# A change to a kernel

A Trainium2 kernel in Tile. Each change is traced through the code before it is run; then its result is given, and at the end why.

## The inputs

From the reference program:

~~~python
D_MODEL = 1024
BATCH = 1
SEQ = 1024
DEPTH = 1
A_HEADS = 8
A_HEAD_DIM = 64
A_WIDTH = A_HEADS * A_HEAD_DIM
IDX_HEADS = 16
IDX_DIM = 32
TOPK_MAX = 256
QBLK = 128
REL_BUCKETS = 32
REL_MAX_DIST = 128
G_HEADS = 4
G_DK = 64
G_DV = 128
G_KW = G_HEADS * G_DK
G_VW = G_HEADS * G_DV
G_RANK = 16
G_TAU = 16.0
G_CHUNK = 64
N_GROUPS = 4
EXPERTS_PER_GROUP = 8
N_EXPERTS = N_GROUPS * EXPERTS_PER_GROUP
EXPERT_TOP_K = 2
D_EXPERT = 256
DN_ALPHA = (2.0 * DEPTH) ** 0.25
DN_BETA = (8.0 * DEPTH) ** -0.25
LN_EPS = 1e-5
SPLIT_SIZES = (A_WIDTH, A_WIDTH, A_WIDTH, IDX_HEADS * IDX_DIM, IDX_DIM, IDX_HEADS,
               G_KW, G_KW, G_VW, G_VW, G_RANK, D_MODEL, D_MODEL)
VALUE_SEGMENTS = (2, 8)
SPLIT_OFFSETS = tuple(int(v) for v in np.cumsum(SPLIT_SIZES)[:-1])
D_IN_PROJ = int(sum(SPLIT_SIZES))
kernel_name = "hybrid_dsa_gla_hmoe_deepnorm_adaln"
~~~

The reference program's inputs, by name, type and shape:

~~~text
x: float32 [1, 1024, 1024]
c: float32 [1, 1024]
rel_bias: float32 [32, 8]
w_ada: float32 [1, 1024, 6144]
b_ada: float32 [1, 6144]
w_in: float32 [1, 1024, 5696]
gla_w_gate: float32 [1, 16, 256]
gla_b_gate: float32 [1, 256]
gla_norm_g: float32 [1, 512]
w_branch_a: float32 [1, 512, 1024]
w_branch_b: float32 [1, 512, 1024]
w_out: float32 [1, 1024, 1024]
ln1_g: float32 [1, 1024]
ln1_b: float32 [1, 1024]
w_router_group: float32 [1, 1024, 4]
b_router_group: float32 [1, 4]
w_router_expert: float32 [1, 1024, 32]
b_router_expert: float32 [1, 32]
w_exp_gate: float32 [1, 32, 1024, 256]
w_exp_up: float32 [1, 32, 1024, 256]
w_exp_down: float32 [1, 32, 256, 1024]
ln2_g: float32 [1, 1024]
ln2_b: float32 [1, 1024]
~~~

## The kernel

This version passes the check below. Parts that the changes do not touch are left out, as marked.

~~~python
import math
from contextlib import ExitStack
import numpy as np
import concourse.bass as bass
import concourse.tile as tile
from concourse import mybir
from concourse._compat import with_exitstack
F32 = mybir.dt.float32
F32R = mybir.dt.float32r
BF = mybir.dt.bfloat16
I32 = mybir.dt.int32
U32 = mybir.dt.uint32
AF = mybir.ActivationFunctionType
OP = mybir.AluOpType
AX = mybir.AxisListType
PSUM = bass.MemoryType.PSUM
DRAM = bass.MemoryType.DRAM
D = 1024
S = 1024
NT = S // 128
KT = D // 128
# ... lines 22 to 30 left out
EBUF = 4
NX = 3
NG0 = 4
NG1 = 2
STK_K = 1.5
STK_W = 4.5
STK_M = 3.5
IDXF = 1.25
TKF = 1.03
TKO = 0.05
# ... lines 41 to 62 stand in the diff
STK_0 = 0.0
# ... lines 64 to 74 stand in the diff
TOPK = 256
BIG = -1.0e30
OFF_AQ, OFF_AK, OFF_AV, OFF_IQ, OFF_IK = 0, 512, 1024, 1536, 2048
OFF_GQ, OFF_GK, OFF_GV, OFF_GR, OFF_GLR = 2096, 2352, 2608, 3120, 3632
OFF_GA, OFF_GB = 3648, 4672
N_IN = 5696
def _bucket_onehot():
    d = np.arange(384) - 128
    dist = np.maximum(d, 0)
    df = np.maximum(dist, 1).astype(np.float32)
# ... lines 85 to 91 left out
def block_kernel(ctx, tc, A, out, dbg=None, stop=99):
# ... lines 93 to 95 left out
    ALL = {ET.PE, ET.Activation, ET.DVE, ET.Pool}
    V, SC, PE, GP, SY = nc.vector, nc.scalar, nc.tensor, nc.gpsimd, nc.sync
    const = ctx.enter_context(tc.tile_pool(name="const", bufs=1))
    dram = ctx.enter_context(tc.tile_pool(name="dram", bufs=1, space=DRAM))
    small = ctx.enter_context(tc.tile_pool(name="small", bufs=4))
    jp = const.tile([128, 128], I32, name="jp")
    GP.iota(jp, pattern=[[1, 128]], base=0, channel_multiplier=-1)
    ident = const.tile([128, 128], F32, name="ident")
    V.tensor_scalar(ident, jp, 0.0, None, op0=OP.is_equal)
# ... lines 105 to 108 left out
    def mm3(ps, ah, al, bh, bl, first, last):
        PE.matmul(ps, ah, bh, start=first, stop=False)
        PE.matmul(ps, ah, bl, start=False, stop=False)
        PE.matmul(ps, al, bh, start=False, stop=last)
    def rstd_of(mv, n, name):
        r = small.tile([128, n], F32, name=name)
        GP.tensor_tensor(r, mv, epsc[:, :n], op=OP.add)
        r2 = small.tile([128, n], F32, name=name + "p")
        GP.tensor_tensor(r2, r, mhalf[:, :n], op=OP.pow)
        return r2
# ... lines 119 to 129 left out
    wp = phase1.enter_context(tc.tile_pool(name="w", bufs=2))
    w_in = A["w_in"][0]
    def unit_load(cols):
        n = sum(c for _, c in cols)
        raw = wp.tile([128, KT, 256], F32, name="raw", bufs=1)[:, :, :n]
        o = 0
        for c0, c in cols:
            SY.dma_start(raw[:, :, o:o + c], w_in[:, c0:c0 + c].rearrange("(k p) n -> p k n", p=128))
            o += c
        return raw
    def load_unit(cols):
        raw = unit_load(cols)
        n = raw.shape[2]
        hi = wp.tile([128, KT, 256], F32R, name="whi")[:, :, :n]
        lo = wp.tile([128, KT, 256], F32R, name="wlo")[:, :, :n]
        for k in range(0, KT, 2):
            SC.activation(hi[:, k:k + 2], raw[:, k:k + 2], AF.Copy)
            GP.tensor_tensor(lo[:, k:k + 2], raw[:, k:k + 2], hi[:, k:k + 2].bitcast(F32), op=OP.subtract)
        return hi, lo
    vstk = ExitStack()
    crep = vstk.enter_context(tc.tile_pool(name="cr", bufs=1, side="right")).tile([128, KT, 32], F32, name="crep")
    def ada_bias(g, pool):
        bb = pool.tile([128, 512], F32, name=f"bada{g}", bufs=1)
        for j in range(4):
            c0 = g * 2048 + j * 512
            SC.dma_start(bb[32 * j:32 * j + 32], A["b_ada"][0:1, c0:c0 + 512].to_broadcast([32, 512]))
        return bb
    def ada_step(g, k, ps, pool, bufs):
        for i in range(2):
# ... lines 159 to 161 left out
            for q in range(2):
                j = 2 * i + q
                PE.matmul(ps[32 * j:32 * j + 32], crep[:, k, :], w[:, q * 512:(q + 1) * 512],
# ... lines 165 to 169 left out
    def begin(key, w, m, half, pool):
        ps = begun[key, half] = pool.tile([128, 512], F32, name="pj")[:m]
        sl = slice(half * 512, half * 512 + 512)
        for k in range(4):
            mm3(ps, w[0][:, k, :m], w[1][:, k, :m], hTh[k][:, sl], hTl[k][:, sl], k == 0, False)
    with tc.tile_pool(name="st0", bufs=1) as s0, tc.tile_pool(name="st0w", bufs=2) as s0w, \
            tc.tile_pool(name="st0p", bufs=1, space=PSUM) as pp, \
            tc.tile_pool(name="st0t", bufs=2, space=PSUM) as pt:
# ... lines 178 to 180 left out
        for f in range(2):
            bb = s0.tile([128, 256], F32, name=f"bada{f}")
            for j in range(4):
                c0 = j // 2 * 1024 + f * 512 + j % 2 * 256
                SC.dma_start(bb[32 * j:32 * j + 32], A["b_ada"][0:1, c0:c0 + 256].to_broadcast([32, 256]))
            bb0.append(bb)
        sg = s0.tile([128, KT], F32, name="sg")
        SC.activation(sg, cc, AF.Sigmoid)
        V.tensor_tensor(cc, cc, sg, op=OP.mult)
        V.tensor_copy(crep, cc[:, :, None].to_broadcast([128, KT, 32]))
        xs = [s0.tile([128, D], F32, name=f"x{t}") for t in range(NT)]
# ... lines 192 to 197 left out
        def part(f, k):
            w = s0w.tile([128, 2, 512], F32, name="wada", bufs=SWB)
            SY.dma_start(w, A["w_ada"][0, k * 128:(k + 1) * 128, :2 * D].rearrange(
                "p (j f n) -> p j f n", j=2, f=2)[:, :, f])
            for j in range(4):
                PE.matmul(aps0[f][32 * j:32 * j + 32], crep[:, k, :],
                          w[:, j // 2, j % 2 * 256:j % 2 * 256 + 256], start=(k == 0), stop=(k == KT - 1),
                          tile_position=(0, 32 * j), skip_group_check=True)
        def normal(half):
            for t in range(half * 4, half * 4 + 4):
                mv = stats1024(xs[t], "x0")
                r = rstd_of(mv[:, 1:2], 1, "r0")
                V.tensor_scalar(xs[t], xs[t], mv[:, 0:1], r, op0=OP.subtract, op1=OP.mult)
        def transposed(half, k):
            tp = pt.tile([128, 512], F32, name="tp")
            for q in range(4):
                PE.transpose(tp[:, q * 128:(q + 1) * 128], xs[half * 4 + q][:, k * 128:(k + 1) * 128], ident)
            SC.activation(xT[k][:, half * 512:half * 512 + 512], tp, AF.Copy)
        def columns(f):
            V.tensor_tensor(bb0[f], aps0[f], bb0[f], op=OP.add)
            cps = pt.tile([128, 512], F32, name="tp")[:, :256].rearrange("p (b j) -> p b j", b=2)
            for b in range(2):
                PE.transpose(cps[:, b, :], bb0[f][:, b * 128:(b + 1) * 128], ident)
            k = slice(4 * f, 4 * f + 4)
            V.tensor_copy(ccol[:, 0, k].rearrange("p (q b) -> p b q", b=2), cps[:, :, 0:64:32])
            V.tensor_scalar(ccol[:, 1, k].rearrange("p (q b) -> p b q", b=2), cps[:, :, 64:128:32], 1.0, None, op0=OP.add)
        def modulated0(half, k):
            sl = slice(half * 512, half * 512 + 512)
            x_ = xT[k][:, sl]
            V.tensor_scalar(x_, x_, ccol[:, 1, k:k + 1], ccol[:, 0, k:k + 1], op0=OP.mult, op1=OP.add)
            SC.activation(hTh[k][:, sl], x_, AF.Copy)
            (GP if k in SGP else V).tensor_tensor(hTl[k][:, sl], x_, hTh[k][:, sl].bitcast(F32), op=OP.subtract)
# ... lines 230 to 280 left out
    def start(gen, delay=0.0):
        streams.append([gen, now[0] + delay])
# ... lines 283 to 296 left out
    dgate = dram.tile([2 * D, S], F32, name="dgate")
    dada = dram.tile([4, D], F32, name="dada")
    def feat_group(w, m0, m, half, key=None):
        ps = begun.pop((key, half), None)
# ... lines 301 to 303 left out
        sl = slice(half * 512, half * 512 + 512)
        for k in range(k0, KT):
            mm3(ps, w[0][:, k, m0:m0 + m], w[1][:, k, m0:m0 + m], hTh[k][:, sl], hTl[k][:, sl],
# ... lines 307 to 309 left out
    def tok_group(w, t):
        ps = pj.tile([128, 512], F32, name="pj")[:, :256]
        sl = slice(t * 128, t * 128 + 128)
        for k in range(KT):
            mm3(ps, hTh[k][:, sl], hTl[k][:, sl], w[0][:, k], w[1][:, k], k == 0, k == KT - 1)
# ... lines 315 to 321 left out
    ixw = idxs.enter_context(tc.tile_pool(name="ixw", side="right", bufs=2))
    ixr = idxs.enter_context(tc.tile_pool(name="ixr", side="right", bufs=3))
    iks = ix1.tile([128, S], F32R, name="iks")
    def stack_load(src, rows):
        raw = ixw.tile([128, S], F32, name="sraw")
        SY.dma_start(raw, bass.AP(tensor=src.tensor, offset=src.offset, ap=[[0, 128 // rows], [S, rows], [1, S]]))
        return raw
    def high_low(dst, raw, low):
        SC.activation(dst, raw, AF.Copy)
        for r in low:
            GP.tensor_tensor(dst[r], raw[r], dst[r].bitcast(F32), op=OP.subtract)
    LOW64, LOW0 = slice(64, 128), slice(0, 64)
    stacks, written, heads = {}, {}, [0]
    ipp = []
    def first_unit(w):
        for half in range(2):
            ps, sl = feat_group(w, 0, 64, half, "k")
            SC.activation(c0T[:, sl], ps, AF.Copy)
        SY.dma_start(diq[512:544], c0T[0:32])
        written["k"] = now[0]
    def stack_work():
        raw = stack_load(diq[512:544], 32)
        yield STK_0
        for half in range(2):
            ps = ipp[0].tile([128, S], F32, name="ips")[:, :512].rearrange("p (t c) -> p t c", c=128)
            for q in range(4):
                t = half * 4 + q
                PE.transpose(ps[:, q, :64], c0T[:, t * 128:(t + 1) * 128], ident[:64, :64])
# ... lines 350 to 352 left out
        high_low(iks, raw, (slice(32, 64), slice(96, 128)))
# ... lines 354 to 366 left out
    def iq_tile(w, m):
        f_ = ixw.tile([128, S], F32, name="iqf")
        for half in range(2):
            ps, sl = feat_group(w, (m % 2) * 128, 128, half, "q" if m == 0 else None)
            SC.activation(f_[:, sl], ps, AF.Copy)
        SY.dma_start(diq[m * 128:(m + 1) * 128], f_)
        written[m] = now[0]
        if m == 0:
            pjx.close()
            ipp.append(idxs.enter_context(tc.tile_pool(name="ipp", bufs=3, space=PSUM)))
            start(stack_work())
    def idx_work():
        for h in range(IH):
            while (h, "s") not in written or now[0] < written[h, "s"] + 2.6:
                yield 0.6
            for i in range(NT):
                n = (i + 1) * 128
                ps = ipp[0].tile([128, S], F32, name="ips")[:, :n]
                for c in range(0, n, 512):
                    e = min(c + 512, n)
                    PE.matmul(ps[:, c:e], stacks[h][:, i * 128:(i + 1) * 128], iks[:, c:e], start=True, stop=True)
# ... lines 388 to 399 left out
    def topk_work():
# ... lines 401 to 406 left out
        for r in range(TOPK // 8):
            for two in zip(order_[::2], order_[1::2]):
                m8 = [small.tile([128, 8], F32, name="m8", bufs=8) for _ in two]
# ... lines 410 to 430 left out
    def open_gla():
        gl1 = gl["1"] = glx.enter_context(tc.tile_pool(name="gl1", bufs=1, side="right"))
# ... lines 433 to 439 left out
        SY.dma_start(gl["ng"], A["gla_norm_g"][0:1].to_broadcast([128, 512]))
# ... lines 441 to 444 left out
        V.tensor_scalar(mi, jp, 0, None, op0=OP.is_ge)
        V.memset(mi[0:64, 64:128], 0)
        gl["attT"] = []
        for i in range(2):
            a = gl1.tile([128, 2, 128], F32, name=f"attT{i}")
            GP.memset(a, 0.0)
            gl["attT"].append(a)
    def gla_unit_a(p, w):
        gl1 = gl["1"]
        q_ = gl1.tile([128, S], F32, name="gq")
        k_ = gl1.tile([128, S], F32, name="gk")
        for half in range(2):
            ps, sl = feat_group(w, 0, 128, half)
            SC.activation(q_[:, sl], ps, AF.Copy, scale=0.125)
# ... lines 459 to 463 left out
    def decays(p):
        gl1, bg, wg = gl["1"], gl["bg"], gl["wg"]
        q_, k_ = GL[p]["qrel"], GL[p]["kst"]
        b_ = gl1.tile([128, S], F32, name="gb")
# ... lines 468 to 478 left out
        SC.activation(e_, e_, AF.Exp, scale=-1.0)
        yield 1.0
        SC.activation(e_, e_, AF.Ln, bias=1.0)
        yield 1.5
        GP.tensor_tensor(lg, lg, e_, op=OP.subtract)
# ... lines 484 to 490 left out
        SC.activation(e_, b_, AF.Exp, scale=1.0 / 16)
# ... lines 492 to 495 left out
        GP.tensor_tensor(qin, q_, e_, op=OP.mult)
        SC.activation(b_, lg, AF.Exp, scale=-1.0 / 16)
        yield 2.3
        GP.tensor_tensor(q_, q_, b_, op=OP.mult)
        SC.activation(lg, lg, AF.Exp, scale=1.0 / 16)
        yield 2.3
        GP.tensor_tensor(k_, k_, lg, op=OP.mult)
# ... lines 503 to 519 left out
    def gla_work(p):
        g, gpp, glw, attT = GL[p], gl["p"], gl["w"], gl["attT"]
        def scores_(t):
# ... lines 523 to 531 left out
            at = attT[t % 2]
# ... lines 533 to 589 left out
        for t in range(NT):
            kt, at = nx
# ... lines 592 to 633 left out
    def rel_bias(tb):
        with tc.tile_pool(name="bset", bufs=1, side="right") as bs, tc.tile_pool(name="bpp", bufs=2, space=PSUM) as bp:
# ... lines 636 to 663 left out
    def load_pair(p, wait):
        pool = AP_[p % 2]
        def raw(src):
# ... lines 667 to 674 left out
        GP.tensor_tensor(kl, kr, kh.bitcast(F32), op=OP.subtract)
# ... lines 676 to 686 left out
    def convert(cols, dst):
        raw = unit_load(cols)
# ... lines 689 to 691 left out
        hi = wp.tile([128, KT, 256], F32R, name="whi")[:, :, :n]
        lo = wp.tile([128, KT, 256], F32R, name="wlo")[:, :, :n]
# ... lines 694 to 703 left out
        for _ in range(NG0):
# ... lines 705 to 727 left out
    for f, a, cols in todo_:
# ... lines 729 to 735 left out
        elif f == "values":
            finish(gl["steps"])
            bias = open_values()
# ... lines 739 to 766 left out
    wbp = ostk.enter_context(tc.tile_pool(name="wbp", bufs=2))
    def load_branch(src, f):
        raw = wbp.tile([128, 4, 128], F32, name="raw", bufs=2)
        SY.dma_start(raw, A[src][0][:, f * 128:(f + 1) * 128].rearrange("(k p) n -> p k n", p=128))
        hi = wbp.tile([128, 4, 128], F32R, name="whi")
        lo = wbp.tile([128, 4, 128], F32R, name="wlo")
        SC.activation(hi, raw, AF.Copy)
        GP.tensor_tensor(lo, raw, hi.bitcast(F32), op=OP.subtract)
        return hi, lo
# ... lines 776 to 779 left out
    def scores(p, s, i):
# ... lines 781 to 783 left out
        r = slice(64 * s, 64 * s + 64)
        tk = slice(i * 128, i * 128 + 128)
# ... lines 786 to 791 left out
        for c, e in [(0, n)] if n <= 512 else [(0, min(f, 512)), (min(f, 512), n)]:
            ps = app.tile([128, 512], F32, name="asp", bufs=ASB)[:, :e - c]
            PE.matmul(ps, qs[:, tk], kd[:, c:e], start=True, stop=False)
            PE.matmul(ps, qs[r, tk], kl[r, c:e], start=False, stop=True)
            for a, z in ((c, min(e, f)), (max(c, f), e)):
                if a < z:
                    V.tensor_tensor_reduce(P[:, a:z], ps[:, a - c:z - c], acc[i][:, a:z] if z <= f else mb[:, a - f:z - f],
                                           -0.125, mx[:, o - 1:o] if o else 3.0e38, op0=OP.add, op1=OP.min,
                                           accum_out=mx[:, o:o + 1])
                    o += 1
        SC.activation(P, P, AF.Exp, bias=mx[:, o - 1:o], scale=-1.0, accum_out=mx[:, 3:4])
# ... lines 803 to 806 left out
    def pv(p, u, P):
        o = app.tile([128, 256], F32, name="aop", bufs=1)
        nj = 2 * u + 2
        for j in range(nj):
            js = slice(j * 128, j * 128 + 128)
# ... lines 812 to 814 left out
            for s in range(2):
                if c0 == 0:
                    PE.transpose(tp[:, s, :128], P[s][0][:, js], ident)
                PE.transpose(tp[:, s, 128:], P[s][1][:, js], ident)
# ... lines 819 to 821 left out
            else:
                SC.activation(th[:, :, c0:], tp[:, :, c0:], AF.Copy)
            for s in range(2):
                h = 2 * p + s
                PE.matmul(o[64 * s:64 * s + 64, c0:], vc[:, j, h * 64:(h + 1) * 64], th[:, s, c0:],
                          start=(j == 0), stop=(j == nj - 1), skip_group_check=True)
        sl = slice(u * 256, u * 256 + 256)
        SC.activation(oah[p][:, sl], o, AF.Copy)
        V.tensor_tensor(oal[p][:, sl], o, oah[p][:, sl].bitcast(F32), op=OP.subtract)
    def ada_late():
        for g in (1, 2):
# ... lines 833 to 840 left out
            SY.dma_start(dada[2 * g - 2:2 * g].rearrange("r (j n) -> (r j) n", j=2), bb[::32])
    def branch_b(pool):
        todo = [(half, f) for half in range(2) for f in range(8)]
        w = load_branch("w_branch_b", 0)
        for i, (half, f) in enumerate(todo):
            sl = slice(half * 512, half * 512 + 512)
            if f == 0:
                oh, ol = [], []
                for k in range(4):
                    r = aq1.tile([128, 1024], F32, name="wada", bufs=2)[:, :512]
                    SY.dma_start(r, dob[k * 128:(k + 1) * 128, sl])
                    oh.append(pool.tile([128, 512], F32R, name=f"obh{k}"))
                    ol.append(pool.tile([128, 512], F32R, name=f"obl{k}"))
                    SC.activation(oh[k], r, AF.Copy)
                    V.tensor_tensor(ol[k], r, oh[k].bitcast(F32), op=OP.subtract)
            wn = load_branch("w_branch_b", (f + 1) % 8) if i < 15 else None
            rows_ = slice(D + f * 128, D + (f + 1) * 128)
            gb = pool.tile([128, 512], F32, name="gb", bufs=2)
            SY.dma_start(gb, dgate[rows_, sl])
            ps = app.tile([128, 512], F32, name="adaps", bufs=1)
            for k in range(4):
                mm3(ps, w[0][:, k], w[1][:, k], oh[k], ol[k], k == 0, k == 3)
            V.tensor_tensor(gb, ps, gb, op=OP.mult)
            SY.dma_start(dgate[rows_, sl], gb)
            w = wn
            yield 1
    fillers.append(ada_late())
    pend = None
    for p in range(4):
        for u in range(4):
# ... lines 871 to 875 left out
            if u == 0 and p < 3:
                for _ in load_pair(p + 1, 0):
                    pass
            if p == 2 and u == 3:
                pump(1e9)
                aq0s.close()
                fillers.append(branch_b(att.enter_context(tc.tile_pool(name="bb", bufs=1, side="right"))))
# ... lines 883 to 885 left out
    if "oa" in dbg:
        with tc.tile_pool(name="dbgp", bufs=2) as dp:
# ... lines 888 to 903 left out
    SY.dma_start(br[:, :4], A["b_router_group"][0:1].to_broadcast([128, 4]))
    SY.dma_start(br[:, 8:], A["b_router_expert"][0:1].to_broadcast([128, 32]))
    dx1 = dram.tile([S, D], F32, name="dx1")
    dh2 = dram.tile([S, D], F32, name="dh2")
    dy = dram.tile([2 * S, D], F32, name="dy")
    rows = {}
    pgs = ExitStack()
    pg = pgs.enter_context(tc.tile_pool(name="pg", bufs=8, side="right"))
    mT0 = [[pg.tile([128, 4, 512], F32R, name="pg") for _ in range(2)] for _ in range(2)]
    mT1 = [pg.tile([128, 2, KT, 128], F32R, name="pg") for _ in range(4)]
    wos = ExitStack()
    wo = wos.enter_context(tc.tile_pool(name="wo", bufs=1, side="right"))
    woh, wol = ([wo.tile([128, KT, 256], F32R, name=f"w{n}{u}") for u in range(4)] for n in ("hi", "lo"))
# ... lines 917 to 924 left out
    with tc.tile_pool(name="bw", bufs=3) as bw:
        gt1 = bw.tile([128, D], F32, name="gt1", bufs=1)
        SC.dma_start(gt1, dada[0:1].to_broadcast([128, D]))
        for f in range(8):
            wn = load_branch("w_branch_a", f + 1) if f < 7 else None
            for half in range(2):
                sl = slice(half * 512, half * 512 + 512)
                ga = bw.tile([128, 512], F32, name="ga")
                SY.dma_start(ga, dgate[f * 128:(f + 1) * 128, sl])
                gb = bw.tile([128, 512], F32, name="gb")
                SY.dma_start(gb, dgate[D + f * 128:D + (f + 1) * 128, sl])
                ps = lpp.tile([128, 512], F32, name="yps", bufs=5)
                for k in range(4):
                    mm3(ps, w[0][:, k], w[1][:, k], oah[k][:, sl], oal[k][:, sl], k == 0, k == 3)
                V.tensor_tensor(ga, ps, ga, op=OP.mult)
                V.tensor_tensor(ga, ga, gb, op=OP.add)
# ... lines 941 to 944 left out
                for g_, mh, ml in parts:
                    SC.activation(mh, g_, AF.Copy)
                    V.tensor_tensor(ml, g_, mh.bitcast(F32), op=OP.subtract)
            w = wn
            u, cs = f // 2, slice((f % 2) * 128, (f % 2) * 128 + 128)
            raw = bw.tile([128, KT, 128], F32, name="raw", bufs=2)
            SY.dma_start(raw, A["w_out"][0][:, f * 128:(f + 1) * 128].rearrange("(k p) n -> p k n", p=128))
            for k in range(0, KT, GTK):
                ks = slice(k, k + GTK)
                (GP if f in GTP else V).tensor_tensor(
                    raw[:, ks], raw[:, ks], gt1[:, None, f * 128:(f + 1) * 128].to_broadcast([128, GTK, 128]), op=OP.mult)
                SC.activation(woh[u][:, ks, cs], raw[:, ks], AF.Copy)
                (GP if f in GTL else V).tensor_tensor(wol[u][:, ks, cs], raw[:, ks], woh[u][:, ks, cs].bitcast(F32),
                                                      op=OP.subtract)
# ... lines 959 to 962 left out
    V.tensor_scalar(upper, jp, 0.0, None, op0=OP.is_gt)
    iota = jp.bitcast(F32)
    GP.iota(iota, pattern=[[1, 128]], base=0, channel_multiplier=0, allow_small_or_imprecise_dtypes=True)
    iog = rtp.tile([128, 4, 8], F32, name="iog")
    GP.iota(iog, pattern=[[1, 4], [0, 8]], base=0, channel_multiplier=0, allow_small_or_imprecise_dtypes=True)
    iog = iog.rearrange("p g e -> p (g e)")
    pid = rtp.tile([128, 2, NT], F32, name="pid")
    GP.iota(pid, pattern=[[S, 2], [128, NT]], base=1, channel_multiplier=1, allow_small_or_imprecise_dtypes=True)
# ... lines 971 to 984 left out
        V.tensor_scalar(sf, tps, 0.0, 4096.0, op0=OP.is_equal, op1=OP.mult)
# ... lines 986 to 990 left out
    rt = [{} for _ in range(NT)]
# ... lines 992 to 1002 left out
        V.tensor_scalar(lm, iog, gid, NEG, op0=OP.not_equal, op1=OP.mult)
# ... lines 1004 to 1012 left out
    def weigh(t):
        L, g8, m8 = (rt[t].pop(n) for n in ("L", "g8", "m8"))
        ng_ = rtw.tile([128, 4], F32, name="rng")
        V.tensor_tensor(ng_[:, 0:1], m8[:, 1:2], m8[:, 0:1], op=OP.subtract)
        V.tensor_tensor(L[:, :4], L[:, :4], g8[:, 0:1].to_broadcast([128, 4]), op=OP.subtract)
        SC.activation(L[:, :4], L[:, :4], AF.Exp, accum_out=ng_[:, 1:2])
# ... lines 1019 to 1022 left out
    def place(t):
        PE.matmul(pos[:, t], upper, Mb[:, t], start=True, stop=False, skip_group_check=True)
        PE.matmul(pos[:, t], ones, run[:, t], start=False, stop=True, skip_group_check=True)
        V.tensor_tensor(run[:, t + 1], run[:, t], Mb[:, t], op=OP.add)
        rt[t].update(P=[], E=[])
        for j in range(2):
            E = rtw.tile([128, NE], F32R, name="rE", bufs=6)
            V.tensor_scalar(E, iota[:, :NE], exf[:, j, t:t + 1], pid[:, j, t:t + 1], op0=OP.is_equal, op1=OP.mult)
            rt[t]["E"].append(E)
        for j in range(2):
            scr = rtw.tile([128, NE], F32, name="rscr")
            V.scalar_tensor_tensor(scr, iota[:, :NE], exf[:, j, t:t + 1], pos[:, t], op0=OP.is_equal, op1=OP.mult,
                                   accum_out=psf[:, j, t:t + 1])
        for j in range(2):
            P = rtw.tile([128, 128], F32R, name="rP", bufs=8)
            V.tensor_scalar(P, iota, psf[:, j, t:t + 1], None, op0=OP.is_equal)
            rt[t]["P"].append(P)
    def slots(t):
        for j in range(2):
            PE.matmul(tps, rt[t]["P"][j], rt[t]["E"][j], start=(t == 0 and j == 0), stop=(t == NT - 1 and j == 1))
    def slot_weights(t):
        for j in range(2):
            E = rtw.tile([128, NE], F32, name="rEg", bufs=6)
            V.tensor_scalar(E, iota[:, :NE], exf[:, j, t:t + 1], gat[:, j, t:t + 1], op0=OP.is_equal, op1=OP.mult)
            PE.matmul(gps, rt[t]["P"][j].bitcast(F32), E, start=(t == 0 and j == 0), stop=(t == NT - 1 and j == 1))
    wg_, wu_, wd_ = A["w_exp_gate"][0], A["w_exp_up"][0], A["w_exp_down"][0]
    pages = [0, None, None]
    def page(pool=None):
        if pool is None:
            i = pages[0] % (NPE + 8 + NEW + NEW2)
            pool = pe if i < NPE else pg if i < NPE + 8 else pages[1] if i < NPE + 8 + NEW else pages[2]
            pages[0] += 1
        return pool.tile([128, 2048], F32, name="pg", bufs=(8 if pool is pg else NPE if pool is pe else NEW if pool is pages[1] else NEW2))
    def fetch(e, i, pool=None):
        def exp_rows(w):
            return w[e] if isinstance(e, int) else w[bass.ds(e, 1)].rearrange("o k n -> (o k) n")
        raw = page(pool)
        if i < 2:
            for q, w in enumerate((wg_, wu_)):
                SY.dma_start(raw[:, q * 1024:(q + 1) * 1024],
                             exp_rows(w).rearrange("(p i k) n -> p i (k n)", i=2, k=4)[:, i])
        else:
            SY.dma_start(raw.rearrange("p (k n) -> p k n", k=2), exp_rows(wd_).rearrange("(k p) n -> p k n", p=128))
        return raw
    raws = {}
    todo = [(0, 0), (0, 1)] + [(e + (i < 2), i) for e in range(NE) for i in range(3) if e + (i < 2) < NE]
    def fetch_next(n):
        for _ in range(min(n, len(todo))):
            raws[todo[0]] = fetch(*todo[0])
            todo.pop(0)
    lw = lws.enter_context(tc.tile_pool(name="lw", bufs=2))
    rtw = lws.enter_context(tc.tile_pool(name="rtw", bufs=2))
    lr = lws.enter_context(tc.tile_pool(name="lr", bufs=1))
    xt_, routes = {}, {}
    def load_x(t):
        xt_[t] = lw.tile([128, D], F32, name="lx", bufs=5)
        SY.dma_start(xt_[t], A["x"][0, t * 128:(t + 1) * 128, :])
    prod, mvs = {}, {}
    def products(t, u, k0=0, k1=KT):
# ... lines 1082 to 1084 left out
        ps = prod[t, half][:, (u % 2) * 256:(u % 2) * 256 + 256]
        for k in range(k0, k1):
# ... lines 1087 to 1090 left out
            mm3(ps, mh, ml, woh[u][:, k], wol[u][:, k], k == 0, k == KT - 1)
    def residual(t, half):
        z, sl = xt_[t], slice(half * 512, half * 512 + 512)
        V.scalar_tensor_tensor(z[:, sl], z[:, sl], ALPHA, prod.pop((t, half)), op0=OP.mult, op1=OP.add)
# ... lines 1095 to 1103 left out
    def normalise(t):
# ... lines 1105 to 1108 left out
        SC.activation(z, z, AF.Identity, bias=nm, scale=r)
    def scaled(t, n):
        GP.tensor_tensor(xt_[t], xt_[t], rows[n], op=OP.mult)
# ... lines 1112 to 1117 left out
    def keep(t, z):
        xa = lw.tile([128, D], F32, name="lxa", bufs=1)
        SC.activation(xa, z, AF.Copy, scale=ALPHA)
        SY.dma_start(dx1[t * 128:(t + 1) * 128], xa)
    def first_norm(t):
        V.tensor_tensor(xt_[t], xt_[t], rows["b1"], op=OP.add)
        second_stats(t)
        keep(t, xt_[t])
    def modulated(t):
        z = xt_[t]
        GP.tensor_tensor(z, z, rows["sh2"], op=OP.add)
        (SC if t == NT - 2 else SY).dma_start(dh2[t * 128:(t + 1) * 128], z)
    def fast_first(t):
        z = xt_[t]
        mv, r = mvs[t]
        V.scalar_tensor_tensor(z, z, mv[:, 0:1], rows["g1"], op0=OP.subtract, op1=OP.mult)
        V.scalar_tensor_tensor(z, z, r, rows["b1"], op0=OP.mult, op1=OP.add)
        second_stats(t)
    def fast_second(t):
        z = xt_[t]
        mv, r = mvs[t]
        h = xt_[t] = lw.tile([128, D], F32, name="lx", bufs=5)
        V.scalar_tensor_tensor(h, z, mv[:, 0:1], rows["sc2"], op0=OP.subtract, op1=OP.mult)
        for half in range(2):
            sl = slice(half * 512, half * 512 + 512)
            V.scalar_tensor_tensor(h[:, sl], h[:, sl], r, rows["sh2"][:, sl], op0=OP.mult, op1=OP.add)
# ... lines 1144 to 1146 left out
    def transposed(t):
        hT = hTs[t] = lw.tile([128, KT, 128], F32, name="lhT", bufs=1)
        for half in range(2):
            tp = lpp.tile([128, 512], F32, name="yps", bufs=5).rearrange("p (q t) -> p q t", q=4)
            for q in range(4):
                k = half * 4 + q
                PE.transpose(tp[:, q], xt_[t][:, k * 128:(k + 1) * 128], ident)
            SC.activation(hT[:, half * 4:half * 4 + 4], tp, AF.Copy)
        xt_.pop(t)
    def logits(t, k0=0, k1=KT):
        hT = hTs[t]
        if t == NT - 1 and k0 == 0:
            pls[t % 2] = lpp.tile([128, 512], F32, name="yps", bufs=5)[:, :40]
# ... lines 1160 to 1175 stand in the diff
    load_x(0)
    load_x(1)
    for n, src in (("g1", A["ln1_g"][0:1]), ("b1", A["ln1_b"][0:1]), ("sc2", dada[2:3]), ("sh2", dada[1:2])):
        rows[n] = lr.tile([128, D], F32, name="row" + n)
        SY.dma_start(rows[n], src.to_broadcast([128, D]))
    W = {}
    ews = ExitStack()
    def gather_x(x, gi):
        GP.indirect_dma_start(out=x, out_offset=None, in_=dh2,
                              in_offset=bass.IndirectOffsetOnAxis(ap=gi, axis=0), bounds_check=S - 1, oob_is_err=False)
# ... lines 1186 to 1237 left out
    parts_.append(ew)
    fetch_next(NEW)
    es1 = ews.enter_context(tc.tile_pool(name="es1", bufs=1, side="right"))
    xg = [es1.tile([128, D], F32, name=f"xg{i}") for i in range(NX)]
# ... lines 1242 to 1244 left out
    W[0, 0] = split(raws.pop((0, 0)), 0, True)
# ... lines 1246 to 1248 left out
    W[0, 1] = split(raws.pop((0, 1)), 1, True)
# ... lines 1250 to 1262 left out
        gather_x(xg[i], gidx[:, i:i + 1])
    for i in range(3):
        weigh(t - 2 + i)
    for i in range(4):
        slot_weights(t - 3 + i)
    V.tensor_copy(gsl[:, :NE], gps)
    PE.matmul(pos[:, NT], ones, run[:, NT], start=True, stop=True, skip_group_check=True)
    V.tensor_copy(cnt, pos[:, NT])
    lws.close()
    es2 = ews.enter_context(tc.tile_pool(name="es2", bufs=1))
# ... lines 1273 to 1280 stand in the diff
        for half in range(2):
            tp = pp.tile([128, 4, 128], F32, name="etp", bufs=2)
            hs = slice(half * 4, half * 4 + 4)
            for q in range(4):
                k = half * 4 + q
                PE.transpose(tp[:, q], x[:, k::KT], ident)
            SC.activation(xh[:, hs], tp, AF.Copy)
            V.tensor_tensor(xl[:, hs], tp, xh[:, hs].bitcast(F32), op=OP.subtract)
            yield xh, xl
# ... lines 1290 to 1298 stand in the diff
        SC.activation(sg, ph[:, :256], AF.Silu)
        V.scalar_tensor_tensor(sg, sg, gcol, ph[:, 256:], op0=OP.mult, op1=OP.mult)
        return sg
    def expert_h(pool, pp, sg):
        tp = pp.tile([128, 2, 128], F32, name="ehp", bufs=1)
        for q in range(2):
            PE.transpose(tp[:, q], sg[:, q * 128:(q + 1) * 128], ident)
        hh = pool.tile([128, 2, 128], F32R, name="ehh", bufs=1)
        hl = pool.tile([128, 2, 128], F32R, name="ehl", bufs=1)
        SC.activation(hh, tp, AF.Copy)
        V.tensor_tensor(hl, tp, hh.bitcast(F32), op=OP.subtract)
        return hh, hl
    def expert_down(xpool, pp, W2, Hs):
        y = xpool.tile([128, D], F32, name="ey", bufs=NEY)
        for half in range(2):
# ... lines 1314 to 1321 stand in the diff
                                     bounds_check=2 * S - 1, oob_is_err=False)
    def load_xa(q):
        t = len(xa)
        a = page(pg).rearrange("p (t n) -> p t n", t=2)
        q.dma_start(a, dx1[t * 128:(t + 2) * 128].rearrange("(t p) n -> p t n", p=128))
        xa.extend([a[:, 0], a[:, 1]])
    blk = rtp.tile([1, 32], I32, name="blk")
    def overflow_tables(bank):
        flat = wr.rearrange("p k n -> p (k n)")
        nb, onef, cb, ex_, scr = (flat[:, i * NE:(i + 1) * NE] for i in range(5))
# ... lines 1332 to 1334 left out
        V.tensor_scalar(nb, cnt, 128.0, None, op0=OP.is_gt)
# ... lines 1336 to 1338 left out
        V.tensor_tensor_scan(cb, onef, nb, 0.0, op0=OP.mult, op1=OP.add)
        V.tensor_tensor(ex_, cb, nb, op=OP.subtract)
        yield
        be = bank[0:1].rearrange("p (o e) -> p o e", e=NE)
        V.tensor_tensor(be, cb[0:1, None, :].to_broadcast([1, NO, NE]), iota[0:1, :NO, None].to_broadcast([1, NO, NE]),
                        op=OP.is_le)
        V.memset(bf, 0.0)
        V.tensor_reduce(bf[:, :NO], be, axis=AX.X, op=OP.add)
# ... lines 1347 to 1351 left out
        V.tensor_scalar(pi, pi, 7, None, op0=OP.arith_shift_right)
        V.tensor_copy(p7, pi)
        V.scalar_tensor_tensor(psf, p7, -128.0, psf, op0=OP.mult, op1=OP.add)
        for t in range(NT):
            for j in range(2):
                V.scalar_tensor_tensor(scr, iota[:, :NE], exf[:, j, t:t + 1], ex_, op0=OP.is_equal, op1=OP.mult,
                                       accum_out=vid[:, j, t:t + 1])
            if t % 2:
                yield
        V.tensor_tensor(vid, vid, p7, op=OP.add)
        V.scalar_tensor_tensor(vid, p7, 0.0, vid, op0=OP.is_gt, op1=OP.mult)
# ... lines 1363 to 1365 left out
        for t in range(NT):
            for j in range(2):
                if last:
                    PE.matmul(sums, *last, start=(t == 0 and j == 1), stop=False)
                P = es2.tile([128, 128], F32, name="oP", bufs=1)
                GP.tensor_scalar(P, iota, psf[:, j, t:t + 1], None, op0=OP.is_equal)
                E = es2.tile([128, 2, NO], F32, name="oE", bufs=1)
# ... lines 1373 to 1377 left out
        PE.matmul(sums, *last, start=False, stop=True)
        slot_rows(sums[:, 0], NE, NO, rtp)
        V.tensor_copy(gsl[:, NE:], sums[:, 1])
    with tc.tile_pool(name="ex", bufs=2) as ex, tc.tile_pool(name="epp", bufs=1, space=PSUM) as epp:
# ... lines 1382 to 1384 left out
        *_, X = expert_x(ex, epp, xg[0])
        gather_x(xg[0], gidx[:, NX:NX + 1])
        fetch_next(FE0)
        def down(e):
            return expert_down(ex, epp, W.pop((e, 2)), Hs)
        def scatter(y, e):
            sc_ = scatter_y(y, sidx[:, e:e + 1])
            for p_ in prev:
                tc.declare_no_dep(sc_.ins, p_.ins, reason="rows of other slots")
            prev.append(sc_)
        for e in range(NE):
            fetch_next(3)
# ... lines 1397 to 1412 stand in the diff
                next(extra, None)
            if e == NE - 4:
# ... lines 1415 to 1426 stand in the diff
    with tc.If(nblk > 0):
# ... lines 1428 to 1434 stand in the diff
                V.tensor_copy(cols[:, 1:2], sidx[:, bass.ds(b + NE, 1)])
                V.tensor_copy(gc, gsl[:, bass.ds(b + NE, 1)])
                gather_x(xg[0], cols[:, 0:1])
                *_, Xo = expert_x(ow, opp, xg[0])
                ph = expert_up(opp, Wo, Xo)
                scatter_y(expert_down(ow, opp, Wo[2], expert_h(es2, opp, expert_act(es2, ph, gc))), cols[:, 1:2])
    ews.close()
    with tc.tile_pool(name="fin", bufs=NT) as fp, tc.tile_pool(name="fpp", bufs=4, space=PSUM) as fpp:
        rr = []
        for t in range(NT):
            r1 = fp.tile([128, D], F32, name="fr1")
# ... lines 1446 to 1453 stand in the diff
        m_, q_, r_, n_ = (st[:, i] for i in range(4))
# ... lines 1455 to 1528 stand in the diff
    return {"bucket_onehot": _bucket_onehot()}
_INS = ['x', 'c', 'rel_bias', 'w_ada', 'b_ada', 'w_in', 'gla_w_gate', 'gla_b_gate', 'gla_norm_g', 'w_branch_a',
        'w_branch_b', 'w_out', 'ln1_g', 'ln1_b', 'w_router_group', 'b_router_group', 'w_router_expert',
        'b_router_expert', 'w_exp_gate', 'w_exp_up', 'w_exp_down', 'ln2_g', 'ln2_b']
def kernel(**inputs):
    import concourse.bacc as _bacc
    import concourse.tile as _tile
    from concourse.bass_utils import run_bass_kernel_spmd as _run
    nc = _bacc.Bacc("TRN2", target_bir_lowering=False, num_devices=1)
# ... lines 1538 to 1544 left out
    out = nc.dram_tensor("out_0_dram", (1, S, D), F32, kind="ExternalOutput").ap()
# ... lines 1546 to 1549 left out
~~~

## The check

Each version is built for the chip and then run in the instruction-level simulator with its race detector on. The run must end, and the outputs must be finite and agree with the reference within bounds. A version can fail by a data race, a semaphore race, a deadlock, NaN or inf, wrong values, a read of memory that it has not written, or a refusal by the build. The simulator fills memory that was never written with NaN and refuses most reads of bytes that still belong to an earlier tile. Tile gives a tile its slot at its first write; tiles of one tag take their slots in the order in which the code first writes them, while other ready work may be reordered; a deadlock over slots is found when the kernel is built.

## Change 1, to the kernel above

~~~diff
--- before.py
+++ after.py
@@ -41,22 +41,18 @@
 PW0 = 7.0
 DVF = 1.2
 GLD = 2.9
-FSC = 2.4
-FSH = 6.0
-FPE = (0, 2, 4, 6)
-FPO = (1, 3)
-FX0 = 3
+FPO = (1, 3, 5)
+FX0 = 4
 NPE = 2
 NEW = 1
-NEW2 = 3
+NEW2 = 1
+RING = 4
 NEY = 3
 KL7 = 5
 GTK = 4
 GTL = (3, 7)
 GTP = (0, 1, 2, 4, 5, 6)
 FET = {0: 2, 4: 2, 5: 3, 6: 1, 7: 2}
-FX1 = 0
-FXA = (1,)
 ADAS = 2
 SGP = (2, 4, 6)
 SW0 = 7
@@ -64,11 +60,10 @@
 SF1 = 4
 SWB = 6
 BBS = (4, 4, 4, 4)
-GDVE = (1, 3, 5, 7)
 DCOPY = (1, 4)
 ASB = 3
 FE1 = 0
-FE0 = 4
+FE0 = 3
 KTR = 0
 EPS = 1e-5
 ALPHA = 2.0 ** 0.25
@@ -1160,16 +1155,23 @@
         for k in range(k0, k1):
             PE.matmul(pls[t % 2], hT[:, k], wr[:, k], start=(k == 0), stop=(k == KT - 1), skip_group_check=True)
     parts_ = []
-    def split(raw, i, lo_pool):
-        pool = parts_[i // 2]
-        hi = pool.tile([128, 2048], F32R, name=f"ehi{i}")
-        lo = pool.tile([128, 2048], F32R, name=f"elo{i}")
+    slot_ = [0]
+    def split(raw, i, lo_pool=False):
+        made = []
         for c in range(2):
-            s_ = slice(c * 1024, c * 1024 + 1024)
-            SC.activation(hi[:, s_], raw[:, s_], AF.Copy)
-            (GP if lo_pool else V).tensor_tensor(lo[:, s_], raw[:, s_], hi[:, s_].bitcast(F32), op=OP.subtract)
-        how = dict(rearrange_str="p (w k n) -> p k w n", w=2, k=4) if i < 2 else dict(rearrange_str="p (k n) -> p k n", k=2)
-        return hi.rearrange(**how), lo.rearrange(**how)
+            n = slot_[0] % (2 * RING)
+            slot_[0] += 1
+            hi, lo = (parts_[n // RING].tile([128, 1024], F32R, name=f"e{x}{n}") for x in ("hi", "lo"))
+            if i < 2:
+                src = raw.rearrange("p (w c n) -> p c w n", w=2, c=2)[:, c]
+                h3, l3 = (x.rearrange("p (w n) -> p w n", w=2) for x in (hi, lo))
+                made += [tuple(x.rearrange("p (w k n) -> p k w n", w=2, k=2)[:, k] for x in (hi, lo)) for k in range(2)]
+            else:
+                src, h3, l3 = raw[:, c * 1024:(c + 1) * 1024], hi, lo
+                made.append((hi, lo))
+            SC.activation(h3, src, AF.Copy)
+            (GP if lo_pool else V).tensor_tensor(l3, src, h3.bitcast(F32), op=OP.subtract)
+        return made
     def on(f, t, *a):
         if 0 <= t < NT:
             f(t, *a)
@@ -1273,8 +1275,6 @@
     parts_.append(ews.enter_context(tc.tile_pool(name="ew1", bufs=1, side="right")))
     if NEW2:
         pages[2] = ews.enter_context(tc.tile_pool(name="ew2", bufs=1, side="right"))
-    rows["gt2"] = es2.tile([128, D], F32, name="rowgt2")
-    SC.dma_start(rows["gt2"], dada[3:4].to_broadcast([128, D]))
     def expert_x(xpool, pp, x):
         xh = xpool.tile([128, KT, 128], F32R, name="xh", bufs=1)
         xl = xpool.tile([128, KT, 128], F32R, name="xl", bufs=1)
@@ -1290,9 +1290,7 @@
     def expert_up(pp, W, X):
         ph = pp.tile([128, 512], F32, name="eph", bufs=2)
         for k in range(KT):
-            wh, wl = W[k // 4]
-            mm3(ph.rearrange("p (w n) -> p w n", w=2), X[0][:, k], X[1][:, k], wh[:, k % 4], wl[:, k % 4],
-                k == 0, k == KT - 1)
+            mm3(ph.rearrange("p (w n) -> p w n", w=2), X[0][:, k], X[1][:, k], *W[k // 4][k % 4], k == 0, k == KT - 1)
         return ph
     def expert_act(pool, ph, gcol):
         sg = pool.tile([128, 256], F32, name="esg", bufs=1)
@@ -1314,8 +1312,8 @@
             ps = pp.tile([128, 512], F32, name="eyp", bufs=2)
             cs = slice(half * 512, half * 512 + 512)
             for k in range(2):
-                mm3(ps, Hs[0][:, k], Hs[1][:, k], W2[0][:, k, cs], W2[1][:, k, cs], k == 0, k == 1)
-            V.tensor_tensor(y[:, cs], ps, rows["gt2"][:, cs], op=OP.mult)
+                mm3(ps, Hs[0][:, k], Hs[1][:, k], *(x[:, cs] for x in W2[k]), k == 0, k == 1)
+            SC.activation(y[:, cs], ps, AF.Copy)
         return y
     def scatter_y(y, si):
         return GP.indirect_dma_start(out=dy, out_offset=bass.IndirectOffsetOnAxis(ap=si, axis=0), in_=y, in_offset=None,
@@ -1397,16 +1395,16 @@
             more = e + 1 < NE
             ph = expert_up(epp, (W.pop((e, 0)), W.pop((e, 1))), X)
             if more:
-                W[e + 1, 0] = split(raws.pop((e + 1, 0)), 0, False)
+                for i in range(2):
+                    W[e + 1, i] = split(raws.pop((e + 1, i)), i)
             sg = expert_act(es2, ph, gsl[:, e:e + 1])
             if more:
                 *_, X = expert_x(ex, epp, xg[(e + 1) % NX])
                 if e + 1 + NX < NE:
                     gather_x(xg[(e + 1) % NX], gidx[:, e + 1 + NX:e + 2 + NX])
-                W[e + 1, 1] = split(raws.pop((e + 1, 1)), 1, False)
             sc_ = down(e - 1) if e > 0 else None
             Hs = expert_h(es2, epp, sg)
-            W[e, 2] = split(raws.pop((e, 2)), 2, False)
+            W[e, 2] = split(raws.pop((e, 2)), 2)
             if e > 0:
                 scatter(sc_, e - 1)
             if e > 1:
@@ -1415,12 +1413,12 @@
                 xa = []
                 for _ in range(FX0):
                     load_xa(SY)
-                gb = page(pg).rearrange("p (t n) -> p t n", t=2)
+                gb, gt2 = (page(pe).rearrange("p (t n) -> p t n", t=2) for _ in range(2))
                 for j, src in enumerate(("ln2_g", "ln2_b")):
                     SY.dma_start(gb[:, j], A[src][0:1].to_broadcast([128, D]))
+                gt2 = gt2[:, 0]
+                SY.dma_start(gt2, dada[3:4].to_broadcast([128, D]))
         scatter(down(NE - 1), NE - 1)
-        for _ in range(FX1):
-            load_xa(GP)
         assert next(extra, None) is None
     order.close()
     nblk = nc.values_load(blk[0:1, NO:NO + 1], min_val=0, max_val=NO - 1)
@@ -1428,7 +1426,7 @@
         with tc.For_i(0, nblk) as b:
             with tc.tile_pool(name="ow", bufs=1) as ow, tc.tile_pool(name="opp", bufs=1, space=PSUM) as opp:
                 ve = nc.values_load(blk[0:1, bass.ds(b, 1)], min_val=0, max_val=NE - 1)
-                Wo = [split(fetch(ve, i, pg), i, False) for i in range(3)]
+                Wo = [split(fetch(ve, i, pg), i) for i in range(3)]
                 cols = wr[:, 7, :2].bitcast(I32)
                 gc = wr[:, 7, 2:3]
                 V.tensor_copy(cols[:, 0:1], gidx[:, bass.ds(b + NE, 1)])
@@ -1446,8 +1444,6 @@
             SY.dma_start(r1, dy[t * 128:(t + 1) * 128])
             r2 = fp.tile([128, D], F32, name="fr2")
             SY.dma_start(r2, dy[S + t * 128:S + (t + 1) * 128])
-            if t in FXA:
-                load_xa(SY)
             rr.append((r1, r2))
         fs = {}
         st = fp.tile([128, 4, NT], F32, name="fst", bufs=1)
@@ -1455,74 +1451,63 @@
         steps = []
         def at(time, f, *a):
             steps.append((time, len(steps), f, a))
-        def add(t, j):
-            if j == 0:
-                fs[t] = fpp.tile([128, D], F32, name="fps")
+        def summed(t, j, x, first):
+            if first:
+                fs[t, j] = fpp.tile([128, D], F32, name="fps")
             for half in range(2):
                 sl = slice(half * 512, half * 512 + 512)
-                PE.matmul(fs[t][:, sl], ident, (xa[t], *rr[t])[j][:, sl], start=(j == 0), stop=(j == 2))
-        def add_first(t):
-            (GP if t in FPO else V).tensor_tensor(rr[t][0], rr[t][0], xa[t], op=OP.add)
+                PE.matmul(fs[t, j][:, sl], ident, x[:, sl], start=first, stop=not first)
+        def gated(t):
+            V.tensor_tensor(rr[t][0], fs.pop((t, 0)), gt2, op=OP.mult)
         def mean(t):
             r1, r2 = rr[t]
             c = slice(t, t + 1)
-            if t in FPE:
-                SC.activation(r2, fs[t], AF.Copy, scale=-1.0 / D, accum_out=m_[:, c])
+            if t == NT - 1:
+                V.scalar_tensor_tensor(r2, r1, 1.0, xa[t], op0=OP.mult, op1=OP.add, accum_out=m_[:, c])
             else:
-                V.scalar_tensor_tensor(r1, r1, 1.0, r2, op0=OP.mult, op1=OP.add, accum_out=m_[:, c])
-                V.tensor_scalar(m_[:, c], m_[:, c], -1.0 / D, None, op0=OP.mult)
-                fs[t] = r1
+                SC.activation(r2, fs.pop((t, 1)), AF.Copy, accum_out=m_[:, c])
+            GP.tensor_scalar(m_[:, c], m_[:, c], -1.0 / D, None, op0=OP.mult)
         def variance(t):
             c = slice(t, t + 1)
-            SC.activation(rr[t][1], fs[t], AF.Square, bias=m_[:, c], accum_out=q_[:, c])
-        def rstd(t):
-            c = slice(t, t + 1)
+            SC.activation(rr[t][0], rr[t][1], AF.Square, bias=m_[:, c], accum_out=q_[:, c])
             GP.tensor_scalar(q_[:, c], q_[:, c], 1.0 / D, EPS, op0=OP.mult, op1=OP.add)
             GP.tensor_tensor(r_[:, c], q_[:, c], mhalf[:, :1], op=OP.pow)
-            if t not in GDVE:
+            if t in FPO:
                 GP.tensor_tensor(n_[:, c], m_[:, c], r_[:, c], op=OP.mult)
         def scale(t):
+            r2 = rr[t][1]
             c = slice(t, t + 1)
-            if t in GDVE:
-                V.scalar_tensor_tensor(rr[t][0], fs[t], m_[:, c], gb[:, 0], op0=OP.add, op1=OP.mult)
+            if t in FPO:
+                SC.activation(r2, r2, AF.Identity, bias=n_[:, c], scale=r_[:, c])
+                GP.tensor_tensor(r2, r2, gb[:, 0], op=OP.mult)
             else:
-                SC.activation(rr[t][0], fs[t], AF.Identity, bias=n_[:, c], scale=r_[:, c])
-        def gain(t):
-            GP.tensor_tensor(rr[t][0], rr[t][0], gb[:, 0], op=OP.mult)
+                V.scalar_tensor_tensor(r2, r2, m_[:, c], gb[:, 0], op0=OP.add, op1=OP.mult)
         def shift(t):
-            r1 = rr[t][0]
+            r2 = rr[t][1]
             c = slice(t, t + 1)
             n = D // 2 if t == NT - 1 else D
             for o in range(0, D, n):
                 sl = slice(o, o + n)
-                if t in GDVE:
-                    V.scalar_tensor_tensor(r1[:, sl], r1[:, sl], r_[:, c], gb[:, 1, sl], op0=OP.mult, op1=OP.add)
+                if t in FPO:
+                    V.tensor_tensor(r2[:, sl], r2[:, sl], gb[:, 1, sl], op=OP.add)
                 else:
-                    V.tensor_tensor(r1[:, sl], r1[:, sl], gb[:, 1, sl], op=OP.add)
-                SY.dma_start(out[0, t * 128:(t + 1) * 128, sl], r1[:, sl])
+                    V.scalar_tensor_tensor(r2[:, sl], r2[:, sl], r_[:, c], gb[:, 1, sl], op0=OP.mult, op1=OP.add)
+                SY.dma_start(out[0, t * 128:(t + 1) * 128, sl], r2[:, sl])
         for t in range(NT):
-            a = 2.92 * t + (2.92 if FXA and t > FXA[0] else 0.0)
-            if t in FPE:
-                at(a - 4.5, add, t, 0)
-                at(a - 1.4, add, t, 1)
-                at(a, add, t, 2)
-                at(a + 2.0, mean, t)
-                a += 3.0
-            else:
-                at(a - 1.4, add_first, t)
-                at(a + 0.9 * (t in FPO), mean, t)
-                a += 1.3 + 0.9 * (t in FPO)
-            at(a, variance, t)
-            at(a + 1.3, rstd, t)
-            if t in GDVE:
-                at(a + 0.1, scale, t)
-                at(a + 2.0, shift, t)
-            else:
-                at(a + FSC, scale, t)
-                at(a + 3.6, gain, t)
-                at(a + FSH, shift, t)
+            a = 2.65 * t
+            at(a - 1.3, summed, t, 0, rr[t][0], True)
+            at(a, summed, t, 0, rr[t][1], False)
+            at(a + 1.0, gated, t)
+            if t < NT - 1:
+                at(a + 0.5, summed, t, 1, xa[t], True)
+                at(a + 2.2, summed, t, 1, rr[t][0], False)
+                a += 0.9
+            at(a + 2.3, mean, t)
+            at(a + 3.8, variance, t)
+            at(a + 6.0 if t in FPO else a + 4.0, scale, t)
+            at(a + 9.5 if t in FPO else a + 6.3, shift, t)
         with tc.manual_schedule(engines=ALL):
-            for _, _, f, a in sorted(steps):
+            for _, _, f, a in sorted(steps, key=lambda x: x[:2]):
                 f(*a)
     pgs.close()
 def consts():
~~~

### Trace

1. The hunks, in the diff's order.
- Constants: FPO (1,3,5), FX0 4, NEW2 3→1, RING 4, FE0 3; FSC, FSH, FPE, FX1, FXA, GDVE removed.
- `split`: six fixed tags become a ring of 8 hi/lo pairs of [128,1024] F32R, slots 0–3 in `parts_[0]`, 4–7 in `parts_[1]`.
- `rows["gt2"]` and its load removed.
- `expert_up` and `expert_down` use the new lists; `y` is now a ScalarE Copy of `ps`.
- Expert loop: both splits of expert e+1 come right after `expert_up`.
- At e == NE−4: four `load_xa`; `gb` and `gt2` take `pe` pages instead of a `pg` page.
- Overflow block: `split` without its third argument.
- Final stage rewritten: tags "fps", "fr1", "fr2", and `xa`, `gt2`, `gb`, `st`.

2. Does the early ring touch a pool that is not open? `parts_[1]` is appended only after `lws.close()`. The two early splits, (0,0) and (0,1), take n = 0,1 and 2,3, and 3 // 4 = 0, so both use `parts_[0]`.

3. Can the ring deadlock? Each tag has one buffer (`ew1` has bufs=1; `ew` is left out).
- e=0: `up(0)` reads slots 0–3; W[1,0] takes 4,5, W[1,1] takes 6,7, W[0,2] takes 0,1, whose readers are traced earlier.
- e=1: `up(1)` reads 4–7; W[2,0] takes 2,3, W[2,1] takes 4,5 (read by `up(1)`); `down(0)` reads 0,1; W[1,2] takes 6,7.
- e=2: `up(2)` reads 2–5; W[3,0] takes 0,1 (freed by `down(0)`), W[3,1] takes 2,3; `down(1)` reads 6,7; W[2,2] takes 4,5.
- e=3: W[4,*] take 6,7,0,1 and W[3,2] takes 2,3, the pattern of e=0 shifted by two; the last trip splits only (31,2).
- At the peak, W[e+1,0], W[e+1,1] and W[e−1,2] hold 6 of 8 slots. Every write follows the last reader of its slot in trace order.
- In the overflow block three splits take 6 distinct slots before any read, which fits in 8.

4. Do the indices match? The raw page for i<2 is laid out (w, k=4, n=256). The rearrange `(w c n)` with c=2 gives n=512, so half c holds k = 2c, 2c+1 for each w. The hi tile is (w, k=2, n=256), and `[:, k]` yields [p, w, 256]. `made[2c+k]` is the old index k%4. For i=2 the page is (k=2, n=1024), so `made[c]` is k = c and `x[:, cs]` takes 512 columns. Both agree with the old operands.

5. Does the page rotation hold? The cycle is 2+8+1+1 = 12 pages: i 0,1 `pe`, 2–9 `pg`, 10 `pages[1]`, 11 `pages[2]`. `todo` has 96 entries: (0,0), (0,1), then (e+1,0), (e+1,1), (e,2) per expert.
- Before the loop: FET sums to 10, NEW adds 1, FE0 adds 3, giving 14, with FE1 = 0. The old count was 15 on a cycle of 14.
- At `fetch_next(FE0)` two pages are consumed. Fetches 12 and 13 reuse `pe`, held by pages 0 and 1, which the early splits already read.
- At e=0 `fetch_next(3)` traces indices 14–16 into `pg`, whose eight slots hold indices 2–9. Their slots free only with the splits of trip 0, traced later.
- The old code fetched 15–17 on cycle 14, reusing the slots of 1, 2, 3, so indices 16 and 17 already waited for later-traced splits. Tile gives the slot at the first write, so these DMAs wait.
- In the new code fetch m waits for the split of page m−12. At trip e the fetches are 14+3e..16+3e, waiting on pages 2+3e..4+3e, which trip e splits.
- Do those splits depend on a later SY DMA? Their raw pages were fetched four trips earlier, gathers and scatters run on GP, and PE inputs come from those. No cycle passes through SY.

6. The end of the rotation, e=28. Fetched count after trip e is 17+3e; trip 26 reaches 95 and trip 27 reaches 96.
- Pages 86–93 sit in `pg`, 84 and 85 in `pe`, 94 in `pages[1]`, 95 in `pages[2]`.
- Trip 28 splits 86–88, trip 29 splits 89–91, trip 30 splits 92–94, trip 31 splits 95.
- The four `load_xa` come after trip 28's splits: three slots are free and the fourth frees in trip 29.
- `gb` and `gt2` take the two `pe` slots, which held 84 and 85, both split in trip 27.
- `xa` gets 8 entries: t = 0, 2, 4, 6, covering dx1 rows 0–1023.

7. Does the overflow block find pages? `xa` holds 4 of the 8 `pg` slots until the end, and `fetch(ve, i, pg)` needs 3. The old code held 3+1 = 4 there, the same count. `pe` must stay open through the final stage; its lifetime is in lines left out. That is the open point of the change, since `gb` and `gt2` are read after `ews.close()`.

8. Final arithmetic. `fs[t,0]` = r1 + r2 through `ident`, with start on the first matmul of each half, and each half is its own 2 KiB bank. `gated` gives r1 = sum × gt2, one PSUM input. `fs[t,1]` = xa + r1. `mean` copies it to r2 with the row sum, then scales by −1/D. `variance` writes Square(r2 − mean) into r1 as scratch. For FPO: r2·r + n_, times g, plus b. Otherwise (r2 + m)·g·r + b. For t=7, r2 = r1 + xa on VectorE. The gate is linear, so moving it after the sum preserves the value.

9. Step order for tile t, a = 2.65t: −1.3, 0, +0.5, +1.0 (`gated`), +2.2, then mean +3.2, variance +4.7, scale +4.9 or +6.9, shift +7.2 or +10.4. For t=7: gated +1.0, mean +2.3, variance +3.8, scale +4.0, shift +6.3. Each `fs.pop` follows its matmuls, and `r_`, `n_` are written in `variance` before use. The Square read of r2 is traced before `scale` overwrites it, which Tile orders.

10. PSUM slots: "fps" is 2 banks × 4 bufs = 8 banks. `fs[t,0]` lives from −1.3 to +1.0, `fs[t,1]` from +0.5 to +3.2, and `fs[t+1,0]` starts at +1.35. At most 2 or 3 are live, under 4.

11. Space. The ring is 16 × 4 KiB = 64 KiB against the old 6 × 8 = 48 KiB. The first pool's share of the ring stays 32 KiB, the second grows 16 KiB, `ew2` shrinks 16 KiB and `rowgt2` frees 4 KiB. The net is smaller.

12. Legality. GP operands (`m_`, `q_`, `r_`, `n_`, `mhalf`, r2, `gb`) are all in SBUF. `gt2` is read as `[:, 0]`, the half its DMA writes, from `dada[3]`, stored in `ada_late`. The sort key avoids comparing functions.

13. Forecast. No printed line shows a fault. The riskiest new access is the ring write of W[e+1,1] over slots read by `expert_up(e)`, closed by that call being traced first. The remaining risks are the unseen lifetime of `pe` and a slot cycle in the shorter page rotation. A pass is the expected result.

Verdict before the run: it passes the check (chance of passing: 70 in 100).

### Result

The version passed the check. It also gave the right result on a Trainium2 chip.

## Why change 1 passed

A near version deadlocked:

~~~text
DeadlockException: Deadlock detected!
Tile pg_14430 (needed by I-14397, BassTileConditionalBlock from kernel.py::1425) is waiting for a slot of tag 'pg' (without tag= or offset=, a tile's tag is its name) of pool 'pg' (bufs=8); only 6 of that tag's slots are held (by pg_14094, pg_14096, pg_14098, pg_14100, pg_14102, pg_14103), but this control-flow block can't start until as many are free as its body uses.
If the tiles on a line above must be live at the same time, raise bufs= for their tag or give some of them another tag.
  line 1531, in kernel: with _tile.TileContext(nc) as tc:
~~~

From that version to this one:

~~~diff
--- before.py
+++ after.py
@@ -1414,5 +1414,5 @@
                 for _ in range(FX0):
                     load_xa(SY)
-                gb, gt2 = (page(pg).rearrange("p (t n) -> p t n", t=2) for _ in range(2))
+                gb, gt2 = (page(pe).rearrange("p (t n) -> p t n", t=2) for _ in range(2))
                 for j, src in enumerate(("ln2_g", "ln2_b")):
                     SY.dma_start(gb[:, j], A[src][0:1].to_broadcast([128, D]))
~~~

The tightest place is the slot count of tag "pg" in pool `pg` (bufs=8) when `tc.If(nblk > 0)` starts. The rule comes from the message: the control-flow block "can't start until as many are free as its body uses". The body runs `fetch(ve, i, pg)` for i in range(3), so it needs 3 free slots.

At `e == NE - 4`, FX0 = 4 calls of `load_xa` take 4 `pg` pages. The final stage, after the block, reads them, so they stay held across it.

In the near version `gb, gt2 = (page(pg)...)` took 2 more. That gives 4 + 2 = 6 held, the message's count, likely these six tiles. Only 2 stay free against 3 needed, and the holders are released only after the block that waits for them.

This version writes `page(pe)`. `pg` holds 4, and 4 are free. `gb` and `gt2` take the two `pe` slots (NPE = 2), last used by pages 84 and 85, which trip 27 splits. The block never asks `pe` for a page.

The earlier kernel put `gb` in `pg` safely: FX0 = 3 plus `gb` held 4, and its last `load_xa` came after the block.

The version passed the check, and a separate chip run gave the right result.

The trace in hindsight. Steps 6 and 7 decided it: `xa` holds 4 of 8 `pg` slots, the block needs 3, and `gb`, `gt2` sit in `pe`.

Step 3 holds: e=0 takes slots 4–7, 0, 1, and e=3 takes 6, 7, 0–3, a shift of 18 mod 8 = 2. Its peak "6 of 8" counts the tiles whose reads are still to be traced; while `expert_up(e)` runs, W[e,0] and W[e,1] also keep their slots, so all 8 can be taken once W[e+1,0] is written.

Step 13 named the ring write as riskiest; the near run points to the `pg` count.

Step 5's count of 14 rested on left-out uses of FET and FE1, step 7 on `pe`'s unseen lifetime. The pass settles both open doubts, that lifetime and the rotation.

To carry over. When a change moves long-lived tiles into a tag that a `tc.If` body also allocates from, count the tiles of that tag held across the block and check that bufs minus that count covers all the tiles the body takes.
